# A change to a kernel

A Trainium2 kernel in raw Bass. Each change is traced through the code before it is run; then its result is given, and at the end why.

## The inputs

From the reference program:

~~~python
D_MODEL = 1024
BATCH = 1
SEQ = 512
DEPTH = 2
GRID_W = 64
CTX_LEN = 256
Q_BLOCK = 128
EPS = 1e-6
ROPE_BASE = 10000.0
H_A = 8
Q_LORA = 384
KV_LORA = 256
NOPE_A = 64
ROPE_A = 32
V_A = 64
H_B = 4
DH_B = 64
V_B = 2 * DH_B
D_FF = 2816
CONV_W = 3
QKV_B = H_B * 2 * DH_B
IN_W = Q_LORA + KV_LORA + ROPE_A + 3 * QKV_B + 2 * D_MODEL
N_EVEN = (DEPTH + 1) // 2
N_ODD = DEPTH // 2
POOL_WINDOWS = (2, 4, 8, 16)
POOL_GROUPS = 4
POOL_WIDTH = D_MODEL // 2
POOL_GDIM = POOL_WIDTH // POOL_GROUPS
SGU_GROUPS = 4
SGU_WIDTH = D_MODEL // 2
SGU_GDIM = SGU_WIDTH // SGU_GROUPS
SGU_CHUNK = 128
EVEN_IN = POOL_WIDTH + 2 * SGU_WIDTH
EVEN_MIX = POOL_WIDTH + SGU_WIDTH
NSA_HEADS = 8
NSA_KV_GROUPS = 2
NSA_HPG = NSA_HEADS // NSA_KV_GROUPS
NSA_HEAD_DIM = 64
NSA_WIDTH = NSA_HEADS * NSA_HEAD_DIM
NSA_KV_WIDTH = NSA_KV_GROUPS * NSA_HEAD_DIM
CMP_BLOCK = 32
CMP_STRIDE = 16
CMP_HIDDEN = 128
SEL_BLOCK = 64
SEL_TOPK = 16
WINDOW = 512
FORCE_SCORE = 1.0e4
ROPE_THETA = 500000.0
def setup_inputs(seed=0):
    out = dict(first_inputs(seed))
    for name, value in second_inputs(seed + 1).items():
        if name != "x":
            out[name + "_2"] = value
    return out
def setup_inputs(seed=0):
    import zlib
    import numpy as np
    out = dict(_drawn_inputs(seed))
    spreads = {}
    factors = {'g_mix': 8.0,
     'g_ffn': 3.745,
     'g_q': 8.0,
     'g_kv': 8.0,
     'lam_q1': 7.201,
     'lam_k1': 8.0,
     'lam_q2': 6.692,
     'lam_k2': 7.873,
     'g_sub': 8.0,
     'conv_b': 8.0,
     'ev_sgu_ln_b_2': 6.504,
     'od_cmp_k_pos_2': 8.0}
    for name, (base, spread) in spreads.items():
        noise = np.random.default_rng([zlib.crc32(name.encode()), seed]).standard_normal(out[name].shape)
        drawn = base * np.exp(spread * noise) if base else spread * noise
        out[name] = __import__('jax').numpy.asarray(drawn.astype(out[name].dtype))
    for name, factor in factors.items():
        out[name] = (out[name] * factor).astype(out[name].dtype)
    return out
~~~

## The kernel

This version passes the check below. Parts that the changes do not touch are left out, as marked.

~~~python
import itertools
import math
from contextlib import ExitStack
import numpy as np
from concourse import mybir
P = 128
D = 1024
DC = D // P
N_LAT, N_CTX = 512, 256
N_TOK = N_LAT + N_CTX
CTX, LAT = (0, N_CTX), (N_CTX, N_TOK)
DEPTH = 2
GRID_W = 64
EPS = 1e-6
H_A, NOPE_A, ROPE_A, V_A = 8, 64, 32, 64
Q_LORA, KV_LORA = 384, 256
H_B, DH_B = 4, 64
F = 2816
FC = F // P
# ... lines 20 to 27 left out
T2 = 512
# ... lines 29 to 96 left out
    nk, at, out = ROWS[name] // P, 0, []
# ... lines 98 to 108 left out
    at, out = 0, {}
# ... lines 110 to 114 left out
C2, NV2 = columns(VEC2)
# ... lines 116 to 123 left out
        self.sem, self.name, self.step, self.count, self.at = sem, name, step, 0, {}
# ... lines 125 to 128 left out
        self.at[key] = self.count
# ... lines 130 to 133 left out
    def wait_ge(self, signal, *key):
        if signal.known is None:
            return
        self.wait_count(signal.sem, signal.name, signal.known[key] * signal.step)
# ... lines 138 to 147 left out
    def take(self, queue, *key, place=None):
        i = self.n % len(self.views) if place is None else place
        self.n += place is None
        assert key not in self.where, (self.name, key)
        if self.held[i] is not None and self.given_back is not None:
            name, event = self.given_back[self.held[i]]
            queue.wait_ge(self.signals[name], *event)
        self.held[i] = key
        self.where[key] = i
        return self.views[i]
    def at(self, *key):
        return self.views[self.known[key] if self.known else 0]
    def back(self, key, signal, *event):
        self.given[key] = signal.name, event
        return signal(*event)
# ... lines 163 to 172 left out
        self.arena, self.at, self.end = arena, start, end
# ... lines 174 to 257 left out
    start, at = [], 0
# ... lines 259 to 269 left out
        lo = scored.get(2 * per_head * (n - 1) - 1, -1) + 1 if n > 1 else 0
        hi = scored[2 * per_head * n] - 1
# ... lines 272 to 297 left out
        out.extend((what, y) for at, y in ob.get(what, ()) if at == x)
# ... lines 299 to 329 left out
def build(nc, dram, out, book):
    with ExitStack() as ctx:
# ... lines 332 to 348 left out
        arena = ctx.enter_context(nc.sbuf_tensor("arena", [P, arena_n], F32))
# ... lines 350 to 355 left out
        def buffers(name, views):
            b = Buffers(name, views, book, signals)
            rings.append(b)
            return b
        pe, act, dve, pool, sp = (Queue() for _ in range(5))
        banks = buffers("bank", [psum[:, b * BANK:(b + 1) * BANK] for b in range(8)])
# ... lines 362 to 366 left out
        product = signal("product")
        turned = signal("turned")
        copied = signal("copied")
        squared = signal("squared")
        logged = signal("logged")
        rooted = signal("rooted")
        h_hi = signal("h_hi")
# ... lines 374 to 380 left out
        h_lo = signal("h_lo")
        halves_sum = signal("halves_sum")
        w_lo = signal("w_lo")
        scaled = signal("scaled")
        normed = signal("normed")
# ... lines 386 to 392 left out
        modded = signal("modded")
        added = signal("added")
        conv = signal("conv")
        conv_part = signal("conv_part")
# ... lines 397 to 407 left out
        small_in = load("vec2")
# ... lines 409 to 416 left out
        x_back = {(c, s): load(f"x_back_{c}_{s[0]}") for s in (LAT, CTX) for c in (0, 4)}
        o_in = [load(f"o_{i}") for i in range(3)]
        common = Layout(arena, 0, arena_n)
        raw = [common(SLOT) for _ in range(N_SLOTS)]
# ... lines 421 to 427 stand in the diff
        row_all = common(2 * T2)
        rstd_all = common(2 * T2)
        rstd = rstd_all.rearrange("p (a b) -> p a b", a=2)
        vec2 = common(DEPTH, NV2)
        vecx = common(NV2X)
        vec = common(DEPTH, NV1)
        common_end = common.at
        rows = buffers("row", [row_all[:, i * T2:(i + 1) * T2] for i in range(2)])
        lay = Layout(arena, common_end, arena_n)
        X = lay(DC, N_TOK)
# ... lines 438 to 442 left out
        lam_s = lay(DEPTH, 5)
        gsub_s = lay(DEPTH)
# ... lines 445 to 492 left out
        def dve_prepare():
# ... lines 494 to 501 left out
            dve.e.tensor_tensor(ws[:, i, 1, 0:nk * w], raw_view(key), ws[:, i, 0, 0:nk * w].bitcast(F32),
                                ALU.subtract).then_inc(*w_lo(*key))
# ... lines 504 to 526 left out
        def mm3_side(products, gates):
            n = len(gates)
            for k in range(n):
                pe.wait_ge(*gates[k])
                last = []
                for dst, pairs in products:
                    a, b = pairs[k]
                    pe.e.matmul(dst, a[0], b[0], start=k == 0, stop=False)
# ... lines 535 to 543 stand in the diff
                banks.take(pe, site, s, place=6 + which)
# ... lines 545 to 555 stand in the diff
                pool.wait_ge(squared, site, s, c)
                if c > 1:
                    pool.wait_ge(pooled, site, s, c - 1)
                pool.e.tensor_tensor(acc, acc, rows.at(site, s, c)[:, 0:w], ALU.add).then_inc(
                    *rows.back((site, s, c), pooled, site, s, c))
        def pe_square_summed(site, s, n, w, which):
            pe.wait_ge(pooled, site, s, n - 2)
            pe.wait_ge(squared, site, s, n - 1)
            ps = banks.take(pe, site, s, place=6 + which)
            pe.e.matmul(ps[:, 0:w], ones, rstd[:, which, 0:w], start=True, stop=False)
            pe.e.matmul(ps[:, 0:w], ones, rows.at(site, s, n - 1)[:, 0:w], start=False, stop=True).then_inc(
                *rows.back((site, s, n - 1), product, "square", site, s, n - 1))
        def act_log(site, s, n, w, which, width):
            act.wait_ge(product, "square", site, s, n - 1)
            act.e.activation(rstd[:, which, 0:w], banks.at(site, s)[:, 0:w], ACT.Ln, bias=eps_col,
                             scale=1.0 / width).then_inc(*banks.back((site, s), logged, site, s))
        def act_root(site, s, w, which):
            act.wait_ge(logged, site, s)
            act.e.activation(rstd[:, which, 0:w], rstd[:, which, 0:w], ACT.Exp, scale=-0.5).then_inc(*rooted(site, s))
        scratch = Layout(arena, region, arena_n)
        first_w = [scratch(SLOT) for _ in range(8)]
        junk = scratch(D)
# ... lines 578 to 580 left out
        lam_inits = [0.8 - 0.6 * math.exp(-0.3 * l) for l in range(DEPTH)]
# ... lines 582 to 586 left out
        def sp_setup():
            sp.e.dma_start(silu_c, dram["c_pair"].rearrange("(c p) t -> p c t", p=P)).then_inc(*c_in())
            sp.e.dma_start(ident, dram["ident"]).then_inc(*ident_in())
            for b in range(8):
# ... lines 591 to 595 left out
                if b == 5:
                    x_src = dram["x_t"].rearrange("(c p) t -> p c t", p=P)
                    for s in STREAMS:
                        for c in (0, 4):
                            sp.e.dma_start(X[:, c:c + 4, s[0]:s[1]], x_src[:, c:c + 4, s[0]:s[1]]).then_inc(
# ... lines 601 to 605 left out
            sp.e.dma_start(vec2, dram["vec2"].rearrange("l p n -> p l n")).then_inc(*small_in("vec2"))
            sp.e.dma_start(vecx, dram["vec2x"]).then_inc(*small_in("vecx"))
        def pool_setup():
            pool.e.memset(ones, 1.0).then_inc(*filled("ones"))
            pool.e.memset(eps_col, EPS).then_inc(*filled("eps"))
# ... lines 611 to 625 left out
        def act_setup():
# ... lines 627 to 641 left out
            act.e.activation(lam_s[:, :, 2:4], lam_s[:, :, 0:2], ACT.Exp).then_inc(*exped("lam"))
            act_prepare()
        def dve_setup():
# ... lines 645 to 662 left out
            dve.e.tensor_tensor(lam_p, lam_q, lam_k, ALU.mult).then_inc(*modded("lam_p"))
            dve.wait_ge(modded, "lam_p")
            dve.e.tensor_reduce(lam_s[:, :, 0:2], lam_p, AX.X, ALU.add).then_inc(*dotted("lam"))
            dve.wait_ge(exped, "lam")
            for l in range(DEPTH):
                dve.e.scalar_tensor_tensor(
                    out=lam_s[:, l, 4:5], in0=lam_s[:, l, 3:4], scalar=-lam_inits[l], in1=lam_s[:, l, 2:3],
                    op0=ALU.add, op1=ALU.subtract).then_inc(*modded("lam", l))
# ... lines 671 to 679 left out
        def dve_mods(l, groups, streams):
            for g in groups:
                for s in range(streams):
                    v = mods[l][:, g * DC:(g + 1) * DC, s]
                    a = C1["b_ada"][0] + g * DC
                    dve.e.tensor_tensor(v, v, vec[:, l, a:a + DC], ALU.add).then_inc(*modded("bias", l, g, s))
# ... lines 686 to 712 left out
        def act_modulate(l, which, shift_group):
            for i, s in enumerate(STREAMS if which == 0 else mine(l)):
                for c in range(DC):
                    hi, _ = h_part(c, *s)
                    act.wait_ge(scaled, l, which, s, c)
                    act.e.activation(hi, mod_y[which].at(l, s, c)[:, 0:s[1] - s[0]], ACT.Identity,
                                     bias=mod(l, shift_group, c, i)).then_inc(*h_hi(l, which, s, c))
# ... lines 720 to 780 left out
        def act_latents(l):
# ... lines 782 to 806 left out
            act.e.activation(KRF[kr, CTX[0]:CTX[1]], banks.at("kr", l, CTX)[kr, 0:N_CTX], ACT.Copy,
                             scale=kc("scale_a")[kr, :]).then_inc(*banks.back(("kr", l, CTX), copied, "kr", l, CTX))
# ... lines 809 to 1033 left out
        def act_heads(l):
# ... lines 1035 to 1037 left out
            for item in head_items(l, "act"):
# ... lines 1039 to 1069 left out
                elif what == "b_qk":
                    n, h, g, s = at
                    dst = (q_half, k_half)[g](n, 0)[:, s[0]:s[1]]
                    scale = DH_B ** -0.5 if g == 0 and s == CTX else 1.0
# ... lines 1074 to 1076 left out
                elif what == "b_rope":
                    n, h, g = at
                    act.wait_ge(roped, l, "qk"[g], n)
                    act.e.activation((q_half, k_half)[g](n, 0)[:, LAT[0]:LAT[1]], QT, ACT.Copy,
                                     scale=1.0 if g else DH_B ** -0.5).then_inc(*w_half("qk"[g], l, n, LAT))
                elif what == "scores":
# ... lines 1083 to 1088 left out
                    for sub in range(1 if p["kind"] == "A" else 2):
# ... lines 1090 to 1093 left out
                        row = P2[:, t % 2, :] if sub else score_rows(t)
# ... lines 1095 to 1135 left out
                elif what == "ob_root":
                    n, = at
                    for s in mine(l):
                        act.wait_ge(product, "ob", l, n, s)
                        act.e.activation(SQ_B[:, n % 2, s[0]:s[1]], banks.at("ob", l, n, s)[:, 0:s[1] - s[0]], ACT.Ln,
                                         bias=eps_col, scale=1.0 / P).then_inc(*banks.back(("ob", l, n, s), logged, "ob", l, n, s))
# ... lines 1142 to 1144 left out
        def dve_heads(l):
# ... lines 1146 to 1151 left out
            def weigh(t):
                p, _ = tile_of(pairs, t)
                st = stats[:, t % n_stat, :]
                row, row2 = score_rows(t)[:, 0:p["keys"]], P2[:, t % 2, 0:p["keys"]]
# ... lines 1156 to 1164 left out
            for item in head_items(l, "dve"):
# ... lines 1166 to 1207 left out
                elif what == "b_qk":
# ... lines 1209 to 1217 left out
                    else:
                        scale = 1.0 if g else DH_B ** -0.5
# ... lines 1220 to 1425 left out
        def pool_merge(l):
            for j in range(4):
                pool.wait_ge(gate_out[j], l, len(early_gates(mine(l))) - 4 + j)
            for i, (m, s) in enumerate(merge_steps(l)):
                n = s[1] - s[0]
                pool.wait_ge(scaled, "branch", l, m, s, 1)
                pool.e.tensor_tensor(MG[:, m, s[0]:s[1]], PG[:, 2 * (i % 2), 0:n], PG[:, 2 * (i % 2) + 1, 0:n], ALU.add
                                     ).then_inc(*added("merge", l, m, s))
        def act_split(site, s, src, ready):
            for k in range(DC):
                hi, _ = h_part(k, *s)
                act.wait_ge(*ready(k))
                act.e.activation(hi, src(k), ACT.Copy).then_inc(*h_hi(site, s, k))
        def dve_split(site, s, src, part=h_part):
            for k in range(0, DC, 2):
                hi, lo = part(k, *s)
                dve.wait_ge(h_hi, site, s, k)
                dve.e.tensor_tensor(lo, src(k), hi.bitcast(F32), ALU.subtract).then_inc(*h_lo(site, s, k))
        def pool_split(site, s, src, part=h_part):
            for k in range(1, DC, 2):
                hi, lo = part(k, *s)
                pool.wait_ge(h_hi, site, s, k)
                pool.e.tensor_tensor(lo, src(k), hi.bitcast(F32), ALU.subtract).then_inc(*pool_lo(site, s, k))
        def split_gates(site, s):
            return [((h_lo, pool_lo)[k % 2], site, s, k) for k in range(DC)]
        def pe_out(l):
            for pair in range(DC // 2):
                w = pe_block("w_out", l, pair)
                for j in range(2):
                    m = 2 * pair + j
                    for s in mine(l):
                        ps = banks.take(pe, "out", l, m, s, place=turn6.next())
                        mm3(ps[:, 0:s[1] - s[0]], [(w(k, j * P, (j + 1) * P), h_part(k, *s)) for k in range(DC)],
                            [(h_lo, ("merged", l), s, k) for k in range(DC)]).then_inc(*product("out", l, m, s))
# ... lines 1460 to 1465 left out
        def act_out(l):
            steps = merge_steps(l)
            for m, s in steps:
# ... lines 1469 to 1472 left out
                act.wait_ge(conv, "out", l, m, s)
# ... lines 1474 to 1478 left out
        def dve_out(l):
            errand("load_x", l)
            for m, s in merge_steps(l):
# ... lines 1482 to 1487 left out
                dve.e.scalar_tensor_tensor(out=x, in0=banks.at("out", l, m, s)[:, 0:s[1] - s[0]], scalar=mod(l, 2, m, i),
                                           in1=x, op0=ALU.mult, op1=ALU.add).then_inc(
# ... lines 1490 to 1502 left out
        def pe_ffn(l):
            for half in range(2):
# ... lines 1505 to 1521 left out
                for m in range(DC):
                    w = pe_block("w_down", 2 * l + half, m)
                    for s in mine(l):
                        ps = banks.take(pe, "down", l, half, m, s, place=turn6.next())
                        mm3(ps[:, 0:s[1] - s[0]], [(w(k, 0, P), hid_part(k, *s)) for k in range(HALF_FC)],
                            [(multiplied_lo, l, half, k, s) for k in range(HALF_FC)]).then_inc(
                            *product("down", l, half, m, s))
# ... lines 1529 to 1534 stand in the diff
                n = s[1] - s[0]
                if s == LAT:
                    act_prepare()
                for g in range(2):
# ... lines 1539 to 1542 left out
                    else:
                        act.wait_ge(h_lo, l, 1, mine(l)[-1], DC - 1)
                    act.wait_ge(product, "up", l, half, m, s, g)
                    act.e.activation(y, banks.at("up", l, half, m, s, g)[:, 0:n], ACT.Identity, bias=vc(l, "conv_b", ch),
                                     scale=vc(l, "conv_w", 2 * FC + ch)).then_inc(*copied("up", l, half, m, s, g))
                ya = Y2[0][:, i % 2, 0:n]
                act.wait_ge(conv, "up", l, half, m, s, 0)
                act.e.activation(ya, ya, ACT.Silu).then_inc(*activated("up", l, half, m, s))
                hi, _ = hid_part(m, *s)
                if half == 1:
                    act.wait_ge(product, "down", l, 0, DC - 1, s)
                act.wait_ge(added, "up", l, half, m, s)
# ... lines 1555 to 1558 left out
            for m in range(DC):
                act_prepare()
                for j, s in enumerate(mine(l)):
                    act.wait_ge(conv, "down", l, 1, m, s)
# ... lines 1563 to 1568 stand in the diff
            for i, (half, m, s) in enumerate(up_steps(l)):
                n = s[1] - s[0]
                if s == LAT:
                    dve_prepare()
                for g in range(2):
# ... lines 1574 to 1576 left out
                    dve.e.scalar_tensor_tensor(out=y[:, 1:n], in0=ps[:, 0:n - 1], scalar=vc(l, "conv_w", ch), in1=y[:, 1:n],
                                               op0=ALU.mult, op1=ALU.add).then_inc(*conv_part("up", l, half, m, s, g))
                    dve.wait_ge(conv_part, "up", l, half, m, s, g)
                    dve.e.scalar_tensor_tensor(out=y[:, 0:n - 1], in0=ps[:, 1:n], scalar=vc(l, "conv_w", 4 * FC + ch),
                                               in1=y[:, 0:n - 1], op0=ALU.mult, op1=ALU.add).then_inc(
                        *banks.back(("up", l, half, m, s, g), conv, "up", l, half, m, s, g))
                hi, lo = hid_part(m, *s)
                dve.wait_ge(hid_hi, l, half, m, s)
                dve.e.tensor_tensor(lo, Y2[0][:, i % 2, 0:n], hi.bitcast(F32), ALU.subtract).then_inc(
# ... lines 1586 to 1588 left out
                if (m, s) == (HALF_FC - 1, mine(l)[-1]):
                    if half == 0:
                        dve.wait_ge(dotted, l, 23, 1, len(mine(l)) - 1)
                        dve_mods(l, [5], len(mine(l)))
                        dve.wait_ge(modded, "bias", l, 5, len(mine(l)) - 1)
                    dve_down(l, half)
        def dve_down(l, half):
            for m in range(DC):
                dve_prepare()
                for i, s in enumerate(mine(l)):
                    x = X[:, m, s[0]:s[1]]
                    dve.wait_ge(product, "down", l, half, m, s)
                    dve.e.scalar_tensor_tensor(out=x, in0=banks.at("down", l, half, m, s)[:, 0:s[1] - s[0]],
                                               scalar=mod(l, 5, m, i), in1=x, op0=ALU.mult, op1=ALU.add).then_inc(
                        *banks.back(("down", l, half, m, s), conv, "down", l, half, m, s))
        def pool_ffn(l):
            for i, (half, m, s) in enumerate(up_steps(l)):
                n = s[1] - s[0]
                ya, yb = (Y2[g][:, i % 2, 0:n] for g in range(2))
                pool.wait_ge(activated, "up", l, half, m, s)
                pool.wait_ge(conv, "up", l, half, m, s, 1)
# ... lines 1610 to 1615 stand in the diff
            for i, s in enumerate(mine(l)):
                act_root((site, l), s, s[1] - s[0], i)
        X1 = X
        X2 = Layout(arena, arena_n - DC * T2, arena_n)(DC, T2)
# ... lines 1620 to 1624 left out
        work2 = (lay2.at, mixer_end)
        MX = Layout(arena, common_end, common_end + DC * T2)(DC, T2)
        HIDS2 = hid[:, 0:2 * HALF_FC * T2].rearrange("p (s c t) -> p s c t", s=2, c=HALF_FC)
        pre_rows = Layout(arena, common_end + DC * T2, work1[1])
# ... lines 1629 to 1634 stand in the diff
        con2_in, sgu_in, pos_in, w2_in, dec_in = (load(n) for n in ("const2", "sgu", "positions", "cmp_w2", "decay"))
        cmp_in = [load(f"cmp_w1_{i}") for i in range(2)]
        HS2 = hs[:, 0:2 * DC * T2].rearrange("p (s c t) -> p s c t", s=2, c=DC)
        hs_rest = hs_words[:, 2 * DC * T2:2 * DC * N_TOK]
        def h2_part(k, a, b):
            return HS2[:, 0, k, a:b], HS2[:, 1, k, a:b]
        def hid2_part(k, a, b):
            return HIDS2[:, 0, k, a:b], HIDS2[:, 1, k, a:b]
        def v2(l, name, j=0):
            return vec2[:, l, C2[name][0] + j:C2[name][0] + j + 1]
        def vx(name, j=0, n=1):
            return vecx[:, C2X[name][0] + j:C2X[name][0] + j + n]
        def k2(name):
# ... lines 1648 to 1653 stand in the diff
                dve.e.scalar_tensor_tensor(out=X2[:, c, :], in0=X1[:, c, LAT[0]:LAT[1]], scalar=vx("g_final", c),
                                           in1=rstd[:, 0, :], op0=ALU.mult, op1=ALU.mult).then_inc(*normed("final", c))
        def pe_x_squares(site):
            for c in range(DC):
                pe_square(site, ALL, c, DC, T2, 0)
        def act_x_squares(site, ready):
            for c in range(DC):
                act.wait_ge(*ready(c))
                act_square(site, ALL, c, X2[:, c, :])
# ... lines 1663 to 1683 stand in the diff
            dve.wait_ge(rooted, site, ALL)
            for c in range(DC):
                dve.e.scalar_tensor_tensor(out=MX[:, c, :], in0=MX[:, c, :], scalar=v2(l, gname, c), in1=rstd[:, 0, :],
                                           op0=ALU.mult, op1=ALU.mult).then_inc(*normed(site, c))
        def pool_post_norm(site):
            for c in range(DC):
                pool.wait_ge(normed, site, c)
                pool.e.tensor_tensor(X2[:, c, :], X2[:, c, :], MX[:, c, :], ALU.add).then_inc(*added(site, c))
        def pe_project(key, w, col, x, nk, gates):
            ps = banks.take(pe, *key, place=turn6.next())
            mm3(ps, [(w(k, col, col + P), x(k, *ALL)) for k in range(nk)], gates).then_inc(*product(*key))
        def pe_side(keys, w, gates):
            dst_of = [banks.take(pe, *key, place=turn6.next()) for key in keys]
            last = mm3_side([(ps, [(w(k, j * P, (j + 1) * P), h2_part(k, *ALL)) for k in range(DC)])
# ... lines 1698 to 1700 left out
        def pe_tokens_side(key, w, width, gates):
            dst_of = [banks.take(pe, *key, tt, place=turn6.next()) for tt in range(TT)]
            last = mm3_side([(ps[:, 0:width], [(h2_part(k, tt * P, (tt + 1) * P), w(k, 0, width)) for k in range(DC)])
# ... lines 1704 to 1706 left out
        def pe_tokens(key, w, width, gates):
            for tt in range(TT):
                ps = banks.take(pe, *key, tt, place=turn6.next())
                mm3(ps[:, 0:width], [(h2_part(k, tt * P, (tt + 1) * P), w(k, 0, width)) for k in range(DC)], gates
                    ).then_inc(*product(*key, tt))
        def act_evict(key, dst, func=ACT.Copy, cols=slice(0, T2), **more):
            act.wait_ge(product, *key)
            act.e.activation(dst, banks.at(*key)[:, cols], func, **more).then_inc(*banks.back(key, copied, *key))
        def pe_out_linear(name, site):
            for pair in range(DC // 2):
                w = pe_block(name, 0, pair)
                gates = [(h_lo, site, ALL, k) for k in range(DC)] if site == "ev_y" else split_gates(site, ALL)
                if pair == 0:
                    pe_side([(name, j) for j in range(2)], w, gates)
                for j in range(2 if pair else 0):
                    pe_project((name, 2 * pair + j), w, j * P, h2_part, DC, gates)
                pe_ends((name, 0, pair), name, 2 * pair + 1)
            pe_square_summed(site, ALL, DC, T2, 0)
        def act_out_linear(name, site):
            for m in range(DC):
# ... lines 1727 to 1730 left out
                act_square_summed(site, ALL, m, DC, T2, 0, MX[:, m, :])
            act_log(site, ALL, DC, T2, 0, D)
            act_root(site, ALL, T2, 0)
        def pool_summed(site):
            for m in range(DC):
                pool_square_summed(site, ALL, m, DC, T2, 0)
        ev1, ev2 = Layout(arena, *work1), Layout(arena, *work2)
        EY = ev2(DC, T2)
        EA, EU, EV = ev1(GC, T2), ev1(GC, T2), ev1(TT, T2)
        gb, bs, wst, pw = ev2(2, T2), ev2(GC, P), ev2(GC, P), ev2(GC, P)
# ... lines 1741 to 1747 stand in the diff
            sp.e.dma_start(wst, dram["sgu_wt"].rearrange("g s t -> s g t")).then_inc(*sgu_in("wt"))
            sp.e.dma_start(pw, dram["pool_w"].rearrange("g a b -> a g b")).then_inc(*sgu_in("pool_w"))
        def pe_even(site):
            for b in range(6):
# ... lines 1752 to 1757 left out
                else:
                    for j in range(2):
                        pe_project(("ev", 2 * b - 4 + j), w, j * P, h2_part, DC, pre_gates(site))
                    pe_ends(("ev_w_in", 0, b), "ev", 2 * b - 3)
        def pe_mixed():
            pe.wait_ge(sgu_in, "pool_w")
            pe.wait_ge(filled, "causal")
            for g in range(GC):
                ps = banks.take(pe, "mixed", g, place=turn6.next())
                for tt in range(TT):
                    pe.wait_ge(added, "ev_ln", tt)
# ... lines 1769 to 1775 left out
        def pool_diff(g):
            steps = POOL_WINDOWS[g].bit_length() - 1
            return ES[steps % 2 + 2 * (g % 2)]
# ... lines 1779 to 1784 stand in the diff
                    if b == 1:
                        act.wait_ge(filled, "ev_eps")
                        for tt in range(TT):
                            act.wait_ge(stat, "ev", tt)
                            act.e.activation(mv[:, tt, 1:2], mv[:, tt, 1:2], ACT.Sqrt, bias=ev_eps[:, 0:1]).then_inc(
                                *activated("ev_sqrt", tt))
                    continue
                if b == 5:
                    for g in range(GC):
                        act_evict(("pool", g), EY[:, g, :], ACT.Copy, scale=vx("pool_scale", g))
# ... lines 1795 to 1799 left out
            for k in range(DC):
                act.wait_ge(*((copied, "pool", k) if k < GC else (added, "mixed", k - GC)))
                act.e.activation(h2_part(k, *ALL)[0], EY[:, k, :], ACT.Copy).then_inc(*h_hi("ev_y", ALL, k))
        def dve_even(site):
# ... lines 1804 to 1811 left out
            for tt in range(TT):
# ... lines 1813 to 1816 left out
                dve.e.tensor_scalar(v, v, mv[:, tt, 0:1], mv[:, tt, 1:2], ALU.subtract, ALU.mult).then_inc(
                    *normed("ev", tt))
            dve.wait_ge(con2_in)
            for g, win in enumerate(POOL_WINDOWS):
# ... lines 1821 to 1824 left out
                while k < win:
# ... lines 1826 to 1828 left out
                    dve.e.tensor_tensor(dst[:, k:T2], src[:, k:T2], src[:, 0:T2 - k], ALU.add).then_inc(
                        *conv_part("pool", g, k))
                    dve.e.tensor_copy(dst[:, 0:k], src[:, 0:k]).then_inc(*conv("pool", g, k))
                    dve.wait_ge(conv, "pool", g, k)
# ... lines 1833 to 1836 left out
                dve.wait_ge(conv, "pool_count", g)
                dve.e.scalar_tensor_tensor(out=pool_diff(g), in0=src, scalar=1.0 / win, in1=EA[:, g, :], op0=ALU.mult,
                                           op1=ALU.subtract).then_inc(*weighed("pool", g))
            dve_prepare()
            dve.wait_ge(sgu_in, "pool_w")
            for g in range(GC):
# ... lines 1843 to 1846 left out
                ins.then_inc(*banks.back(("mixed", g), scaled, "mixed", g))
            dve_prepare()
            for k in range(DC):
                hi, lo = h2_part(k, *ALL)
                dve.wait_ge(h_hi, "ev_y", ALL, k)
                dve.e.tensor_tensor(lo, EY[:, k, :], hi.bitcast(F32), ALU.subtract).then_inc(*h_lo("ev_y", ALL, k))
        def pool_even(site):
            pool.wait_ge(normed, "final", 7)
# ... lines 1855 to 1858 left out
            for tt in range(TT):
                v = EV[:, tt, :]
                pool.wait_ge(normed, "ev", tt)
                pool.e.tensor_tensor(v, v, gb[:, 0, :], ALU.mult).then_inc(*multiplied("ev_ln", tt))
                pool.wait_ge(multiplied, "ev_ln", tt)
                pool.e.tensor_tensor(v, v, gb[:, 1, :], ALU.add).then_inc(*added("ev_ln", tt))
            for g in range(GC):
                pool.wait_ge(scaled, "mixed", g)
                pool.wait_ge(copied, "ev", GC + g)
                pool.e.tensor_tensor(EY[:, 4 + g, :], EY[:, 4 + g, :], EU[:, g, :], ALU.mult).then_inc(*added("mixed", g))
# ... lines 1869 to 1885 left out
        def act_glu(l):
            rot = list(rotary_steps()) if l == 0 else []
            for i, (half, m) in enumerate(glu_steps()):
# ... lines 1889 to 1893 left out
                act.wait_ge(scaled, "glu", l, half, m)
                if half == 1:
                    act.wait_ge(product, "glu_down", l, 0, DC - 1)
                act.e.activation(hid2_part(m, *ALL)[0], g, ACT.Copy).then_inc(*hid_hi("glu", l, half, m))
# ... lines 1898 to 1903 left out
            for c in range(DC):
                act_prepare()
                act.wait_ge(conv, "glu_down", l, c)
# ... lines 1907 to 2025 left out
        RET_IN = [(f"rq{c}", 6 + c // 2, c % 2 * P, RQ[c]) for c in range(4)]
# ... lines 2027 to 2366 left out
        def act_nsa():
            for what, *at in nsa_order("act"):
# ... lines 2369 to 2374 left out
                elif what == "fill_out":
                    name, _, _, view = RET_IN[at[0]]
# ... lines 2377 to 2379 left out
                elif what == "scores":
# ... lines 2381 to 2386 left out
                    for br in range(2):
                        act.e.activation(nsa_row(i, br), banks.at("nsa_s", i, br)[:, 0:nsa_row(i, br).shape[-1]], ACT.Exp,
                                         bias=st[:, br:br + 1], accum_out=st[:, 2 + br:3 + br]).then_inc(
# ... lines 2390 to 2589 left out
        def dve_retention():
            dve.wait_ge(dec_in)
            for what, h in RET_ORDER:
# ... lines 2593 to 2603 left out
                elif what == "mean":
                    dve.wait_ge(product, "ret_mean", h)
                    dve.e.scalar_tensor_tensor(out=RO[x], in0=banks.at("ret_mean", h), scalar=-1.0 / P, in1=RO[x],
                                               op0=ALU.mult, op1=ALU.add).then_inc(
                        *banks.back(("ret_mean", h), conv, "ret", h))
                elif what == "var":
                    r = rstd[:, x, :]
                    dve.wait_ge(rooted, "ret", h)
                    dve.e.scalar_tensor_tensor(out=r, in0=RO[x], scalar=vx("gn_g", h), in1=r, op0=ALU.mult, op1=ALU.mult
                                               ).then_inc(*scaled("ret", h))
# ... lines 2614 to 2621 left out
        def sp_errand(what, *rest):
# ... lines 2623 to 2632 left out
            elif what == "store_o":
# ... lines 2634 to 2636 left out
                sp.wait_ge(scaled, "o", l, i)
                sp.e.dma_start(o_store[p["h"] // 2, half_rows(p["h"]), q], OS_A[0:V_A, i % 2, :]).then_inc(
                    *o_out[i % 2](l, i))
            elif what == "store_ob":
                l, n = rest
                sp.wait_ge(normed, "ob", l, n)
# ... lines 2643 to 2650 left out
            elif what == "load_gate":
# ... lines 2652 to 2656 left out
                if i > 1:
                    sp.wait_ge(added, "merge", l, *merge_steps(l)[i - 2])
# ... lines 2659 to 2671 left out
            elif what == "ada":
# ... lines 2673 to 2679 left out
                sp.e.dma_start(ADA[i], flat("w_ada", l, b)[:, j * D:(j + 1) * D]).then_inc(*ada_in[i](l, b, j))
# ... lines 2681 to 2689 left out
            elif what == "store_x":
                sp.wait_ge(conv, "down", 0, 1, DC - 1, CTX)
                sp.e.dma_start(x_store.rearrange("p (c t) -> p c t", c=DC), X[:, :, LAT[0]:LAT[1]]).then_inc(*x_out())
            elif what == "load_x":
                l, = rest
                for s in mine(l):
                    sp.wait_ge(h_lo, ("merged", l), s, DC - 1)
                for s in mine(l):
                    for c in (0, 4):
                        src = dram["x_t"].rearrange("(c p) t -> p c t", p=P)[:, c:c + 4, s[0]:s[1]] if l == 0 else \
                            x_store.rearrange("p (c t) -> p c t", c=DC)[:, c:c + 4, :]
                        sp.e.dma_start(X[:, c:c + 4, s[0]:s[1]], src).then_inc(*x_back[c, s](l))
# ... lines 2702 to 2706 left out
            elif what == "odd":
                sp.wait_ge(h_lo, "mix_1", DC - 1)
# ... lines 2709 to 2716 left out
        def row_free(l, b):
# ... lines 2718 to 2720 left out
            return "square", ("x1", l), mine(l)[-1], DC - 1
        stored = load("out")
        wide_store = nc.dram_tensor("wide_store", (P, 2 * D), F32).ap()
        x_store = nc.dram_tensor("x_store", (P, DC * N_LAT), F32).ap()
        def site_of(l):
            return ("x0", 0) if l == 0 else ("x2", 0)
        def vector_program():
            dve_setup()
            for l in range(DEPTH):
# ... lines 2730 to 2736 left out
                dve_merge(l)
                dve_out(l)
                dve_modulate(l, 1, 3, ("x1", l))
# ... lines 2740 to 2749 stand in the diff
                dve_pre_norm(f"ffn_{l}", l, "ffn_pre")
                dve_glu(l)
                dve_post_norm(("ffn", l), l, "ffn_post")
        def tensor_program():
            pe_setup()
            for l in range(DEPTH):
                pe_latents(l)
                pe_heads(l)
                pe_merge(l)
# ... lines 2759 to 2765 stand in the diff
                pe_glu(l, f"ffn_{l}")
        def scalar_program():
            act_setup()
            act_roots("x0", 0)
            for l in range(DEPTH):
                act_modulate(l, 0, 0)
                act_latents(l)
                act_heads(l)
                act_merge(l)
# ... lines 2775 to 2783 stand in the diff
                act_x_squares(f"ffn_{l}", lambda c: (added, ("ev_y", "od_y")[l], c))
                act_pre_norm(f"ffn_{l}")
                act_glu(l)
        def pool_program():
            pool_setup()
            for l in range(DEPTH):
# ... lines 2790 to 2792 left out
            for l in range(DEPTH):
                (pool_even, pool_odd)[l](f"mix_{l}")
                pool_summed(("ev_y", "od_y")[l])
                pool_post_norm(("ev_y", "od_y")[l])
                pool_summed(("ffn", l))
                pool_post_norm(("ffn", l))
        def sync_program():
# ... lines 2800 to 2802 left out
            sp.wait_ge(added, ("ffn", DEPTH - 1), DC - 1)
            sp.e.dma_start(out.rearrange("(c p) t -> p c t", p=P), X2).then_inc(*stored())
# ... lines 2805 to 2830 left out
def const_arrays():
# ... lines 2832 to 2858 left out
    scale = f32((NOPE_A + ROPE_A) ** -0.5)
# ... lines 2860 to 2913 left out
def lay_out(i):
# ... lines 2915 to 2940 left out
    vx = {"pool_scale": f["ev_pool_scale_2"][0], "gn_g": f["od_ret_gn_g_2"][0], "g_final": f["g_final"],
# ... lines 2942 to 2968 left out
~~~

## The check

Each version is built for the chip and then run in the instruction-level simulator with its race detector on. The run must end, and the outputs must be finite and agree with the reference within bounds. A version can fail by a data race, a semaphore race, a deadlock, NaN or inf, wrong values, a read of memory that it has not written, or a refusal by the build. The simulator fills memory that was never written with NaN and refuses most reads of bytes that still belong to an earlier tile.

## Change 1, to the kernel above

~~~diff
--- before.py
+++ after.py
@@ -421,7 +421,7 @@
         ident, ones = common(P), common(P)
         stats = common(n_stat, 6)
         silu_c = common(DC, 2)
-        eps_col = common(1)
+        eps_col, both_gain, both_eps = common(1), common(DC), common(1)
         wide_at = common.at
         wide = common(2, D)
         common_rows = common.at
@@ -535,9 +535,9 @@
                     pe.e.matmul(dst, a[0], b[1], start=False, stop=False)
                     last.append(pe.e.matmul(dst, a[1], b[0], start=False, stop=k == n - 1))
             return last
-        def act_square(site, s, c, view):
+        def act_square(site, s, c, view, **more):
             row = rows.take(act, site, s, c)[:, 0:view.shape[-1]]
-            act.e.activation(row, view, ACT.Square).then_inc(*squared(site, s, c))
+            act.e.activation(row, view, ACT.Square, **more).then_inc(*squared(site, s, c))
         def pe_square(site, s, c, n, w, which):
             pe.wait_ge(squared, site, s, c)
             if c == 0:
@@ -545,11 +545,11 @@
             ps = banks.views[6 + which]
             pe.e.matmul(ps[:, 0:w], ones, rows.at(site, s, c)[:, 0:w], start=c == 0, stop=c == n - 1).then_inc(
                 *rows.back((site, s, c), product, "square", site, s, c))
-        def act_square_summed(site, s, c, n, w, which, view):
+        def act_square_summed(site, s, c, n, w, which, view, **more):
             if c == 0:
-                act.e.activation(rstd[:, which, 0:w], view, ACT.Square).then_inc(*squared(site, s, c))
+                act.e.activation(rstd[:, which, 0:w], view, ACT.Square, **more).then_inc(*squared(site, s, c))
             else:
-                act_square(site, s, c, view)
+                act_square(site, s, c, view, **more)
         def pool_square_summed(site, s, c, n, w, which):
             if 0 < c < n - 1:
                 acc = rstd[:, which, 0:w]
@@ -1529,6 +1529,8 @@
                     pe_ends(("w_down", 2 * l + half, m), "down", l, half, m, mine(l)[-1])
             for i, s in enumerate(mine(l)):
                 pe_square_summed(("x2", l), s, DC, s[1] - s[0], i)
+                if l == DEPTH - 1:
+                    pe_square_summed("final", s, DC, s[1] - s[0], 1)
         def act_ffn(l):
             steps = up_steps(l)
             for i, (half, m, s) in enumerate(steps):
@@ -1563,6 +1565,8 @@
                     act.wait_ge(dotted, *last_dot(l, "ffn"))
                     act.wait_ge(h_lo, l, 1, mine(l)[-1], DC - 1)
                     act_square_summed(("x2", l), s, m, DC, s[1] - s[0], j, X[:, m, s[0]:s[1]])
+                    if l == DEPTH - 1:
+                        act_square_summed("final", s, m, DC, s[1] - s[0], 1, X[:, m, s[0]:s[1]], scale=vx("g_final", m))
         def dve_ffn(l):
             part = dict(halves=ada_halves(l, "ffn"), loads=[], done=[])
             ada_load(ADA_FFN, part)
@@ -1610,6 +1614,8 @@
                 pool.e.tensor_tensor(ya, ya, yb, ALU.mult).then_inc(*added("up", l, half, m, s))
             for m, s in merge_steps(l):
                 pool_square_summed(("x2", l), s, m, DC, s[1] - s[0], mine(l).index(s))
+                if l == DEPTH - 1:
+                    pool_square_summed("final", s, m, DC, s[1] - s[0], 1)
         def act_roots(site, l):
             for i, s in enumerate(mine(l)):
                 act_log((site, l), s, DC, s[1] - s[0], i, D)
@@ -1629,6 +1635,7 @@
         pre_y = buffers("pre", [pre_rows(T2) for _ in range(2)])
         GLU = Layout(arena, hid_at + 2 * HALF_FC * T2, mixer_end)(2, T2)
         rot_lay = Layout(arena, hid_at + 2 * HALF_FC * T2 + 2 * T2, mixer_end)
+        first_y = buffers("first_pre", [GLU[:, i, :] for i in range(2)])
         posf = rot_lay(T2)
         rot_tmp = [rot_lay(T2) for _ in range(3)]
         cosn, sinn, cosr, sinr = (wide[:, s, a:a + T2] for s in range(2) for a in (0, T2))
@@ -1648,6 +1655,28 @@
             a, b = K2[name]
             return con2[:, a:b]
         ALL = (0, T2)
+        def dve_both():
+            dve.wait_ge(product, "square", ("x2", 1), LAT, DC - 1)
+            dve.e.tensor_scalar(rstd[:, 1, :], banks.at(("x2", 1), LAT), EPS, D * EPS * EPS, ALU.mult, ALU.add).then_inc(
+                *conv_part("both"))
+            dve.wait_ge(product, "square", "final", LAT, DC - 1)
+            dve.wait_ge(conv_part, "both")
+            dve.e.tensor_tensor(rstd[:, 1, :], rstd[:, 1, :], banks.at("final", LAT), ALU.add).then_inc(
+                *banks.back(("final", LAT), conv, "both"))
+            dve.e.tensor_tensor(both_gain, vx("g_final", 0, DC), vec2[:, 0, C2["mix_pre"][0]:C2["mix_pre"][0] + DC],
+                                ALU.mult).then_inc(*modded("both"))
+            dve.wait_ge(modded, "both")
+        def act_both():
+            act.wait_ge(conv, "both")
+            act.e.activation(rstd[:, 1, :], rstd[:, 1, :], ACT.Ln, scale=1.0 / D).then_inc(*logged("both"))
+            act.wait_ge(logged, "both")
+            act.e.activation(rstd[:, 1, :], rstd[:, 1, :], ACT.Exp, scale=-0.5).then_inc(*rooted("mix_0", ALL))
+        def act_last(l):
+            act.wait_ge(product, "square", ("x2", l), LAT, DC - 1)
+            act.e.activation(rstd[:, 0, :], banks.at(("x2", l), LAT), ACT.Ln, bias=eps_col, scale=1.0 / D).then_inc(
+                *banks.back((("x2", l), LAT), logged, ("x2", l), LAT))
+            act_both()
+            act_root(("x2", l), LAT, T2, 0)
         def dve_final(l):
             dve.wait_ge(rooted, ("x2", l), LAT)
             for c in range(DC):
@@ -1663,21 +1692,26 @@
             act_log(site, ALL, DC, T2, 0, D)
             act_root(site, ALL, T2, 0)
         def dve_pre_norm(site, l, gname):
+            y_of = first_y if site == "mix_0" else pre_y
             dve.wait_ge(rooted, site, ALL)
             for c in range(DC + 1):
                 if c < DC:
-                    y = pre_y.take(dve, site, c)
-                    dve.e.scalar_tensor_tensor(out=y, in0=X2[:, c, :], scalar=v2(l, gname, c), in1=rstd[:, 0, :],
-                                               op0=ALU.mult, op1=ALU.mult).then_inc(*scaled(site, c))
+                    y = y_of.take(dve, site, c)
+                    x, gain_c, r = X2[:, c, :], v2(l, gname, c), rstd[:, 0, :]
+                    if site == "mix_0":
+                        x, gain_c, r = X1[:, c, LAT[0]:LAT[1]], both_gain[:, c:c + 1], rstd[:, 1, :]
+                    dve.e.scalar_tensor_tensor(out=y, in0=x, scalar=gain_c, in1=r, op0=ALU.mult, op1=ALU.mult).then_inc(
+                        *scaled(site, c))
                 if c:
                     hi, lo = h2_part(c - 1, *ALL)
                     dve.wait_ge(h_hi, site, c - 1)
-                    dve.e.tensor_tensor(lo, pre_y.at(site, c - 1), hi.bitcast(F32), ALU.subtract).then_inc(
-                        *pre_y.back((site, c - 1), h_lo, site, c - 1))
+                    dve.e.tensor_tensor(lo, y_of.at(site, c - 1), hi.bitcast(F32), ALU.subtract).then_inc(
+                        *y_of.back((site, c - 1), h_lo, site, c - 1))
         def act_pre_norm(site):
+            y_of = first_y if site == "mix_0" else pre_y
             for c in range(DC):
                 act.wait_ge(scaled, site, c)
-                act.e.activation(h2_part(c, *ALL)[0], pre_y.at(site, c), ACT.Copy).then_inc(*h_hi(site, c))
+                act.e.activation(h2_part(c, *ALL)[0], y_of.at(site, c), ACT.Copy).then_inc(*h_hi(site, c))
         def pre_gates(site):
             return [(h_lo, site, c) for c in range(DC)]
         def dve_post_norm(site, l, gname):
@@ -1741,7 +1775,7 @@
         ES = [ev2(T2) for _ in range(4)]
         bn, mv, ev_eps = ev2(TT, 6), ev2(TT, 2), ev2(1)
         def sp_even():
-            sp.wait_ge(normed, "final", 7)
+            sp.wait_ge(conv, "down", 1, 1, DC - 1, LAT)
             sp.e.dma_start(con2, dram["const2"]).then_inc(*con2_in())
             sp.e.dma_start(gb, dram["sgu_gb"]).then_inc(*sgu_in("gb"))
             sp.e.dma_start(bs, dram["sgu_bs"]).then_inc(*sgu_in("bs"))
@@ -1779,6 +1813,7 @@
         def act_even(site):
             for b in range(6):
                 act_prepare()
+                act.wait_ge(normed, "final", DC - 1)
                 if b < 2:
                     for tt in range(TT):
                         act_evict(("ev_v", b, tt), EV[:, tt, 256 * b:256 * (b + 1)], ACT.Gelu_apprx_tanh, slice(0, 256))
@@ -2740,10 +2775,12 @@
                 dve_ffn(l)
                 if l == 0:
                     errand("store_x")
-            dve_final(1)
             errand("even")
+            dve_both()
             for l in range(DEPTH):
                 dve_pre_norm(f"mix_{l}", l, "mix_pre")
+                if l == 0:
+                    dve_final(1)
                 (dve_even, dve_odd)[l](f"mix_{l}")
                 dve_out_linear()
                 dve_post_norm(("ev_y", "od_y")[l], l, "mix_post")
@@ -2759,7 +2796,8 @@
                 pe_out(l)
                 pe_ffn(l)
             for l in range(DEPTH):
-                pe_x_squares(f"mix_{l}")
+                if l:
+                    pe_x_squares(f"mix_{l}")
                 (pe_even, pe_odd)[l](f"mix_{l}")
                 pe_out_linear(("ev_w_out", "od_w_out")[l], ("ev_y", "od_y")[l])
                 pe_x_squares(f"ffn_{l}")
@@ -2775,9 +2813,12 @@
                 act_out(l)
                 act_modulate(l, 1, 3)
                 act_ffn(l)
-                act_roots("x2", l)
+                if l < DEPTH - 1:
+                    act_roots("x2", l)
+            act_last(1)
             for l in range(DEPTH):
-                act_x_squares(f"mix_{l}", lambda c: (added, ("ffn", 0), c) if l else (normed, "final", c))
+                if l:
+                    act_x_squares(f"mix_{l}", lambda c: (added, ("ffn", 0), c))
                 act_pre_norm(f"mix_{l}")
                 (act_even, act_odd)[l](f"mix_{l}")
                 act_out_linear(("ev_w_out", "od_w_out")[l], ("ev_y", "od_y")[l])
~~~

### Trace

1. Hunks in order.
 - `common`: adds `both_gain` (8 words) and `both_eps` (1 word) per partition. `both_eps` has no printed user.
 - `act_square`, `act_square_summed`: pass `**more` to the activation.
 - `pe_ffn` tail: for l = 1 adds a second summed square, site "final", which = 1, bank 7.
 - `act_ffn` tail: adds Square with `scale=vx("g_final", m)` into `rstd[:, 1]` (m = 0) or a `rows` slot.
 - `pool_ffn` tail: adds "final" rows into `rstd[:, 1]`.
 - `first_y`: a two-slot ring over `GLU`.
 - `dve_both`, `act_both`, `act_last`: new code on banks 6 and 7 and `rstd[:, 0]`, `rstd[:, 1]`.
 - `dve_pre_norm`, `act_pre_norm`: for "mix_0" use X1, `both_gain`, `rstd[:, 1]`, `first_y`.
 - `sp_even`: waits for the last down `conv` instead of `normed("final", 7)`.
 - `act_even`: waits for `normed("final", 7)`.
 - Programs: reordered; mix_0 x-squares dropped.

2. Arithmetic. With S = sum x² and Sf = sum (x·g)², the two norms compose to x·g·gain·rsqrt(Sf/D + EPS·(S/D + EPS)). `dve_both` forms EPS·S + D·EPS² + Sf, and `act_both` takes Ln with `scale=1.0 / D`, then Exp with −0.5. The formula is right; `both_gain` is g_final times mix_pre. Values are not the suspicion.

3. Row ring, l = 1, with the single stream LAT as `act_last` assumes. c = 0 uses no row: ACT writes `rstd[:, 0]` and `rstd[:, 1]`. c = 1 takes one row for x2 and the other for final. c = 2 x2 retakes the first row after Pool's `pooled(("x2",1), LAT, 1)`, and final retakes the second after `pooled("final", LAT, 1)`. c = 7 takes both after `pooled` of 6. Pool handles x2 then final for each m, the same order as ACT. Can this ring stick? PE needs pooled 6 and squared 7 of each site, all of which need only PE work that stands earlier in its queue. No cycle. Keys such as ("final", LAT, c) are new in `rows` and `banks`, so the assertion in `take` holds.

4. PE tail. First x2: waits pooled x2 6 and squared x2 7, then two matmuls to bank 6, the second incrementing `product` as ("square", ("x2",1), LAT, 7). Then final: waits pooled final 6 and squared final 7, then `pe.e.matmul(ps[:, 0:w], ones, rstd[:, which, 0:w], start=True, stop=False)` with which = 1, w = 512. This reads all 512 words of `rstd[:, 1]`. Its completion is shown only by the later increment ("square", "final", LAT, 7).

5. `dve_both`, first instruction: `dve.wait_ge(product, "square", ("x2", 1), LAT, DC - 1)`, then `tensor_scalar(rstd[:, 1, :], banks.at(("x2", 1), LAT), ...)`. The output is `rstd[:, 1, :]`, the very row that holds the sum of final squares 0 to 6. Is the PE read of step 4 over by then? The wait names the x2 count. With that increment as number n, the final one is n+1, and the DVE write is allowed at n.

6. Could something earlier on DVE order it? Before `dve_both` the queue has `dve_down(1, 1)`, whose last printed wait is `product "down"`, and `errand("even")`, which is issued for SP work. The wait on ("square", "final") stands after the `tensor_scalar`, before the `tensor_tensor` only. No printed line puts the PE read, or Pool's last add `acc` for final c = 6, before the DVE write.

7. Concrete schedule. ACT does Square x2 7, then Square final 7. Once x2 7 is squared and pooled x2 6 exists, PE can finish the x2 pair and increment. PE's first final matmul still has to wait for squared final 7, an ACT instruction queued behind. DVE meanwhile is released and writes EPS·S + D·EPS² over the partial sums. PE may then sum a partly or wholly overwritten row. Even where PE starts early, the read and the write overlap unordered. The value would also be wrong, but the unordered write and read come first.

8. Bank 6. `act_last` waits for the same x2 product and reads bank 6 with Ln; `dve_both` reads bank 6 after the same product. Nothing orders ACT against DVE. The Trainium skill's PSUM page says two engines on one bank and quadrant collide, a ScalarE read with a VectorE read included. This is a second unordered meeting. Bank 6 is handed back on `logged` alone, without the DVE read; the next summed square there is "ev_y", which hangs on `h_lo` of mix_0, later on DVE, so that return closes.

9. Bank 7: DVE reads after the final product and returns on `conv("both")`. That is ordered. `rstd[:, 0]` written by ACT's Ln comes after the x2 product, so PE's read of row 0 is done.

10. Order of the rest. ACT waits conv both, roots "mix_0", then roots x2; DVE does pre_norm mix_0 and then `dve_final(1)` on `rooted(("x2",1))`; `act_even` waits normed final 7. DVE needs `h_hi("mix_0", c)`, which ACT issues before `act_even`. No cycle shows. X1 is kept until dve_final by that wait and by `pool_even`.

11. ACT's new read of `vecx` needs the `small_in` load; the wait on it is left out. The overlap of `first_y` with the `ev2` tiles loaded by `sp_even` depends on left-out layout lines. Neither carries the verdict.

12. Ranking: the DVE write of `rstd[:, 1, :]` against PE's (and Pool's) use of the same row is unordered on every schedule, since the guarding wait stands one instruction late. The bank 6 double read is a further conflict. The build and a deadlock show no earlier fault. The forecast is a data race reported by the detector.

Verdict before the run: it fails with a data race (chance of passing: 4 in 100).

### Result

The version failed with a data race.

~~~text
RaceCondition: Single-core race (core 0)
WRITE(arena) without proper synchronization with prior op READ(arena) which is PE instruction #11762, but this WRITE is only synchronized with PE instructions through #11761.
Prior Instruction I-18272 :  PE Matmult wait:S[squared]>=109 out=[dt.float32@psum_set+3584:[[4096, 128], [1, 512]]] in=[dt.float32@arena_set+7998:[[36800, 128], [1, 512]], dt.float32@arena_set+4224:[[36800, 128], [1, 128]]] start_tensor_calc=True stop_tensor_calc=False tile_size=(128, 128) tile_position=(0, 0) 
Current Instruction I-3742 : DVE TensorScalarPtr wait:S[product]>=887 out=[dt.float32@arena_set+7998:[[36800, 128], [1, 512]]] in=[dt.float32@psum_set+3072:[[4096, 128], [1, 512]], 0.000001, 0.000000001024] op0=AluOpType.mult reverse0=False op1=AluOpType.add reverse1=False apply_transpose=False is_tensor_scalar_addr=False is_scalar_tensor_tensor=False is_tensor_tensor_scan=False negate_second_output=False  update:S[conv_part]++1
~~~

## Trying a fix

Steps 5 to 7 found it: DVE I-3742 writes `rstd[:, 1, :]` at `product` 887, while PE #11762 (I-18272) still reads arena +7998 for "final". The final wait must precede that write. Step 8's bank 6 double read needs `act_last` to wait for `conv_part`.

~~~diff
--- before.py
+++ after.py
@@ -1657,8 +1657,7 @@
         ALL = (0, T2)
         def dve_both():
-            dve.wait_ge(product, "square", ("x2", 1), LAT, DC - 1)
+            dve.wait_ge(product, "square", "final", LAT, DC - 1)
             dve.e.tensor_scalar(rstd[:, 1, :], banks.at(("x2", 1), LAT), EPS, D * EPS * EPS, ALU.mult, ALU.add).then_inc(
                 *conv_part("both"))
-            dve.wait_ge(product, "square", "final", LAT, DC - 1)
             dve.wait_ge(conv_part, "both")
             dve.e.tensor_tensor(rstd[:, 1, :], rstd[:, 1, :], banks.at("final", LAT), ALU.add).then_inc(
@@ -1674,4 +1673,5 @@
         def act_last(l):
             act.wait_ge(product, "square", ("x2", l), LAT, DC - 1)
+            act.wait_ge(conv_part, "both")
             act.e.activation(rstd[:, 0, :], banks.at(("x2", l), LAT), ACT.Ln, bias=eps_col, scale=1.0 / D).then_inc(
                 *banks.back((("x2", l), LAT), logged, ("x2", l), LAT))
~~~

The final product follows both PE reads of the row and Pool's adds, and the x2 product as well, so the first DVE write becomes ordered. The ACT read of bank 6 then follows the DVE read, and its return covers both. The added wait closes no cycle, since `dve_both` waits for nothing that `act_last` issues. The remaining risk is a hidden overlap: `first_y`, the earlier `sp_even` loads or the late `dve_final` against left-out layout lines. Chance of passing: 77 in 100.

The patched version passed the check.

The run confirms the patched version in the simulator (not run on a chip); no run tests the bank 6 wait alone. The patch cures the fault and gives up `tensor_scalar` overlapping the final square, and `act_last`'s Ln overlapping `dve_both`'s first instruction. The forecast's "both PE reads of the row" is false: one "final" matmul reads `rstd[:, 1]`, and the other reads a `rows` slot.

## Why change 1 failed

A wait covers only what is ordered before the increment that it names. An x2 increment says nothing of a matmul that PE issues later. The rule comes from the message and from the code's waits. Before the change `act_log` did the first overwrite of a sum row, behind that site's own square product.

A run on a chip could go wrong too (not tried). The Trainium skill's architecture page calls unsynced concurrent access to the same memory a real hazard, and the partial sums could be overwritten before PE has read them.

The trace in hindsight. Steps 4 to 7 decided it, and they hold: the PE read of `rstd[:, 1]` against a DVE write released by the x2 count. The message also bears out the constant of step 2. Step 8's unordered ACT and DVE reads of bank 6 were a second fault; the patched version removes them with `act.wait_ge(conv_part, "both")`, though no message names that pair. Step 11 rested on left-out lines: the passing run reports neither the `small_in` wait nor the `first_y` overlap, which settles both for the simulator only.

To carry over. When a change reuses a row that feeds a matmul as scratch for a later result, check that the wait before the first overwrite covers that matmul's completion, by its own increment or by one ordered after it; the increment of an earlier matmul on the same queue does not.
